# A change to a kernel

A Trainium2 kernel in Tile. Each change is traced through the code before it is run; then its result is given, and at the end why.

## The inputs

From the reference program:

~~~python
D_MODEL = 1024
BATCH = 1
SEQ = 512
DEPTH = 1
CHUNK = 64
QBLOCK = 128
SB_HEADS = 8
SB_HEAD_DIM = 64
SB_WIDTH = SB_HEADS * SB_HEAD_DIM
HG_HEADS = 8
HG_KDIM = 64
HG_VDIM = 64
HG_WIDTH = HG_HEADS * HG_KDIM
HG_VWIDTH = HG_HEADS * HG_VDIM
N_BRANCHES = 2
N_GROUPS = 4
EXPERTS_PER_GROUP = 4
N_EXPERTS = N_GROUPS * EXPERTS_PER_GROUP
TOP_K_INNER = 2
D_EXPERT = 512
IN_COLS = 3 * SB_WIDTH + 2 * HG_WIDTH + 2 * HG_VWIDTH + N_BRANCHES * D_MODEL
EPS = 1e-6
MEM_LEN = 256
RET_HEADS = 8
RET_DK = 64
RET_DV = 64
RET_CHUNK = 128
RET_WIDTH = RET_HEADS * RET_DV
RET_THETA_BASE = 10000.0
DIFF_HEADS = 4
DIFF_DQK = 64
DIFF_DV = 2 * DIFF_DQK
DIFF_WIDTH = DIFF_HEADS * DIFF_DV
Q_BLOCK = 128
MIX_WIDTH = RET_WIDTH + DIFF_WIDTH
RET_QK_COLS = RET_HEADS * RET_DK
DIFF_QK_COLS = DIFF_HEADS * 2 * DIFF_DQK
IN_SIZES = (RET_QK_COLS, RET_QK_COLS, RET_WIDTH, RET_WIDTH, DIFF_QK_COLS, DIFF_QK_COLS, DIFF_WIDTH)
XATTN_HEADS = 4
XATTN_DH = D_MODEL // XATTN_HEADS
def setup_inputs(seed=0):
    out = dict(first_inputs(seed))
    for name, value in second_inputs(seed + 1).items():
        if name != "x":
            out[name + "_2"] = value
    return out
def setup_inputs(seed=0):
    import zlib
    import numpy as np
    out = dict(_drawn_inputs(seed))
    spreads = {}
    factors = {'hg_norm_g': 3.816,
     'b_router_group': 3.286,
     'b_router_expert': 4.951,
     'diff_q_gain_2': 5.593,
     'diff_k_gain_2': 4.491,
     'diff_subln_2': 6.119,
     'group_scale_2': 4.301,
     'norm_x_2': 8.0,
     'norm_mem_2': 8.0,
     'xq_gain_2': 8.0,
     'xk_gain_2': 8.0,
     'norm_ffn_2': 13.956}
    for name, (base, spread) in spreads.items():
        noise = np.random.default_rng([zlib.crc32(name.encode()), seed]).standard_normal(out[name].shape)
        drawn = base * np.exp(spread * noise) if base else spread * noise
        out[name] = __import__('jax').numpy.asarray(drawn.astype(out[name].dtype))
    for name, factor in factors.items():
        out[name] = (out[name] * factor).astype(out[name].dtype)
    return out
~~~

## The kernel

This version passes the check below. Parts that the changes do not touch are left out, as marked.

~~~python
import math
from contextlib import ExitStack
import numpy as np
import concourse.bass as bass
import concourse.tile as tile
from concourse import mybir
F32 = mybir.dt.float32
F32R = mybir.dt.float32r
BF = mybir.dt.bfloat16
U8 = mybir.dt.uint8
I32 = mybir.dt.int32
AF = mybir.ActivationFunctionType
OP = mybir.AluOpType
AX = mybir.AxisListType.X
PSUM = bass.MemoryType.PSUM
DRAM = bass.MemoryType.DRAM
D = 1024
S = 512
NT = 4
EPS = 1e-6
NEG = -1e30
NEXP = 16
HID = 2816
CAP = 96
OVER = 10
NSL = 12
NRX = 8
NRX2 = 12
def shape_constants():
# ... lines 30 to 32 left out
    f32 = np.float32
    c["ident"] = (p == f).astype(f32)
    c["ones64"] = (p // 64 == f // 64).astype(f32)
    c["tri"] = (p >= f).astype(f32)
# ... lines 37 to 44 left out
    c["eid"] = np.broadcast_to(np.arange(16)[None, :], (128, 16)).astype(f32)
    names = ["ident", "ones64", "tri", "strict", "neg_sb", "neg_df", "slot", "tok", "eid", "spare"]
    off, o = {}, 0
    for n in names:
# ... lines 49 to 66 left out
    lev = np.ascontiguousarray(np.concatenate(masks, 1), dtype=f32)
    return {"c_small": small, "c_big": big, "c_mask": lev}, off
CONSTS, OFF = shape_constants()
def bcast_row(ap, n):
    return bass.AP(tensor=ap.tensor, offset=ap.offset, ap=[[0, 128], [1, n]])
def body(tc, a, out):
    nc = tc.nc
    V, A, T, G = nc.vector, nc.scalar, nc.tensor, nc.gpsimd
    es = ExitStack()
    def pool(name, bufs, side=None, space=None, stack=None):
        kw = {}
        if side:
            kw["side"] = side
        if space is not None:
            kw["space"] = space
        return (stack or es).enter_context(tc.tile_pool(name=name, bufs=bufs, **kw))
    def order(later, earlier):
        tc.add_manual_dep(later.ins, earlier.ins.name,
                          mybir.DependencyInfo(mybir.DependencyClass.NoSync, mybir.DependencyReason.DATA),
                          reason="order")
    cp = pool("cp", 1)
    sp = pool("sp", 2)
    wp = pool("wp", 1)
    hp = pool("hp", 1)
    ps = pool("ps", 1, space=PSUM)
    dp = pool("dp", 1, space=DRAM)
    banks = [ExitStack(), None]
    def four_banks(name, pairs=0):
        banks[0].close()
        banks[1] = (pool(name, 1, space=PSUM, stack=banks[0]), 4 - 2 * pairs, pairs)
    four_banks("at0")
    def psum(tag, name="ps"):
        if tag == "at":
            return banks[1][0].tile([128, 512], F32, name=name, tag="at", bufs=banks[1][1])
        return ps.tile([128, 512], F32, name=name, tag=tag, bufs=2)
    def psum2(tag="at2"):
        return banks[1][0].tile([128, 2, 512], F32, name=tag, tag=tag, bufs=banks[1][2])
    def new_hT():
        return (hp.tile([128, 8, S], F32R, name="hTh"), hp.tile([128, 8, S], F32R, name="hTl"))
    x_in = a["x"][0]
    st1 = ExitStack()
    jp = pool("j1", 2, side="right", stack=st1)
    ini = ExitStack()
    ip = pool("ip", 1, side="right", stack=ini)
    csm = ip.tile([128, CONSTS["c_small"].shape[1]], F32, name="csm")
    def gain_row(n):
        g = sp.tile([128, D], F32, name="gain", bufs=1)
        nc.scalar.dma_start(g, bcast_row(a[n], D))
        return g
    xin = [jp.tile([128, D], F32, name="xin", bufs=4) for _ in range(NT)]
    g1 = sp.tile([128, D], F32, name="gain", bufs=1)
    nc.sync.dma_start(xin[0], x_in[0:128, :])
    nc.sync.dma_start(g1, bcast_row(a["ln1_g"], D))
    nc.scalar.dma_start(csm[:, :128], a["c_small"][:, :128])
    raw0 = []
    for t in range(1, NT):
        nc.sync.dma_start(xin[t], x_in[t * 128:(t + 1) * 128, :])
        if t > 1:
            raw0.append(wp.tile([128, 8, 128], F32, name="wraw", tag="wraw", bufs=3))
            c0 = 2048 + (t - 2) * 128
            nc.sync.dma_start(raw0[-1], a["w_in"][0][:, c0:c0 + 128].rearrange("(k p) c -> p k c", p=128))
    nc.sync.dma_start(csm[:, 128:], a["c_small"][:, 128:])
    def cs(n):
        o, w = OFF[n]
        return csm[:, o:o + w]
    epsc = cp.tile([128, 1], F32, name="epsc")
    V.memset(epsc, EPS)
    onec = cp.tile([128, 1], F32, name="onec")
    V.memset(onec, 1.0)
    def ln_exp_tables():
        return tc.keep_in_program_order(A.preload_act_table_set("natural_log_exp_and_others"))
    ln_exp_tables()
    ident = cp.tile([128, 128], F32, name="ident")
    V.tensor_copy(ident, cs("ident"))
    CE = 1024
    def split(src, nk, ncol, raw=None, after=None, new=None, tags=(("whi", 4), ("wlo", 4))):
        if raw is not None:
            w = raw
        else:
            w = new(nk, ncol) if new else wp.tile([128, nk, ncol], F32, name="wraw", tag="wraw", bufs=3)
            nc.sync.dma_start(w, src)
        hi, lo = (wp.tile([128, nk, ncol], F32R, name=t, tag=t, bufs=n) for t, n in tags)
        i1 = A.copy(hi, w)
        i2 = V.tensor_sub(lo, w, hi.bitcast(F32))
        if after:
            order(i1, after[0])
            order(i2, after[1])
        last_split[:] = [i1, i2]
        return hi, lo
    last_split = []
    def load(w2, k0, nk, c0, ncol, after=None, new=None):
        return split(w2[k0 * 128:(k0 + nk) * 128, c0:c0 + ncol].rearrange("(k p) c -> p k c", p=128), nk, ncol,
                     after=after, new=new)
    def parts(x):
        return [q if isinstance(q, list) else [q[:, k, :] for k in range(q.shape[1])] for q in x]
    def mm3(o, lh, ll, rh, rl, first, last):
        T.matmul(o, lh, rh, start=first, stop=False)
        T.matmul(o, lh, rl, start=False, stop=False)
        T.matmul(o, ll, rh, start=False, stop=last)
    def ws(w2, nk, c0, ntile, x, n, evac, lead=0, raws=()):
        xh, xl = parts(x)
        per = CE // (nk * 128)
        got = []
        for j in range(ntile):
            if j % per == 0:
                if j // per < len(raws):
                    got = [split(None, nk, per * 128, raws[j // per])]
                else:
                    got = [load(w2, 0, nk, c0 + j * 128, min(per, ntile - j) * 128)]
            wh, wl = got[0]
            cc = slice((j % per) * 128, (j % per) * 128 + 128)
            if j < lead:
                if j == 0:
                    firsts = []
                o = psum("mm")
                firsts.append((o, wh, wl, cc))
                if j == lead - 1:
                    for hf in range(2):
                        t0, t1 = hf * n // 2, (hf + 1) * n // 2
                        for o, wh, wl, cc in firsts:
                            for k in range(nk):
                                mm3(o[:, t0:t1], wh[:, k, cc], wl[:, k, cc], xh[k][:, t0:t1], xl[k][:, t0:t1],
                                    k == 0, k == nk - 1)
                    for i, f in enumerate(firsts):
                        evac(i, f[0][:, :n])
                continue
            o = psum("mm")
            for k in range(nk):
                mm3(o[:, :n], wh[:, k, cc], wl[:, k, cc], xh[k][:, :n], xl[k][:, :n], k == 0, k == nk - 1)
            evac(j, o[:, :n])
    def ts(w2, nk, c0, ntok, x, evac, by_token=True, tag="mm", after=None, korder=None, new=None):
        xh, xl = parts(x)
        kk = CE // 512
        ks = korder or list(range(0, nk, kk))
        def part(o, w, k0, t):
            wh, wl = w
            for k in range(kk):
                mm3(o, xh[k0 + k][:, t * 128:(t + 1) * 128], xl[k0 + k][:, t * 128:(t + 1) * 128],
                    wh[:, k, :], wl[:, k, :], k0 == ks[0] and k == 0, k0 == ks[-1] and k == kk - 1)
        if by_token:
            ch = [load(w2, k0, kk, c0, 512, after, new) for k0 in ks]
            for t in range(ntok):
                o = psum(tag)
                for k0, w in zip(ks, ch):
                    part(o, w, k0, t)
                evac(t, o)
        else:
            o = [psum(tag[t] if isinstance(tag, list) else tag) for t in range(ntok)]
            for k0 in ks:
                w = load(w2, k0, kk, c0, 512, after, new)
                for t in range(ntok):
                    part(o[t], w, k0, t)
            for t in range(ntok):
                evac(t, o[t])
    def hilo(hi, lo, src):
        A.copy(hi, src)
        last_lo[:] = [V.tensor_sub(lo, src, hi.bitcast(F32))]
    last_lo = []
    def normed(xrow, g, p, pre=None):
        ss = sp.tile([128, 1], F32, name="ss", bufs=4)
        lr = sp.tile([128, 1], F32, name="lnr", bufs=4)
        q = sp.tile([128, 1], F32, name="rstd", bufs=4)
        j = p.tile([128, D], F32, name="hn", bufs=2)
        if pre is None:
            A.activation(j, xrow, AF.Square, accum_out=ss)
        else:
            A.activation(j[:, 512:], xrow[:, 512:], AF.Square, accum_out=ss)
        A.activation(lr, ss, AF.Ln, bias=epsc if pre is None else pre, scale=1.0 / D)
        A.activation(q, lr, AF.Exp, scale=-0.5)
        h = p.tile([128, D], F32, name="hn", bufs=2)
        for c in (0, 512):
            V.scalar_tensor_tensor(h[:, c:c + 512], xrow[:, c:c + 512], q, g[:, c:c + 512], op0=OP.mult, op1=OP.mult)
        return h
    def half_ss(xrow, p):
        ss = sp.tile([128, 1], F32, name="ss", bufs=4)
        j = p.tile([128, 512], F32, name="hj", bufs=1)
        A.activation(j, xrow[:, :512], AF.Square, accum_out=ss)
        pre = sp.tile([128, 1], F32, name="pre", bufs=4)
        V.tensor_scalar(pre, ss, 1.0 / D, EPS, op0=OP.mult, op1=OP.add)
        return pre
    def transposed(h, t, put, tag="tp"):
        for c0 in (0, 4):
            o = psum(tag).rearrange("p (c t) -> p c t", c=4)
            for c in range(4):
                T.transpose(o[:, c, :], h[:, (c0 + c) * 128:(c0 + c + 1) * 128], ident)
            put(c0, t, o)
    def put_hT(hT):
        def f(c0, t, o):
            hilo(hT[0][:, c0:c0 + 4, t * 128:(t + 1) * 128], hT[1][:, c0:c0 + 4, t * 128:(t + 1) * 128], o)
        return f
    def rms_bcast(m, n, p, w=S, rbufs=2, name="rb"):
        q = p.tile([128, S], F32, name=name, bufs=rbufs)[:, :w]
        A.activation(q, m, AF.Ln, bias=epsc, scale=1.0 / n)
        A.activation(q, q, AF.Exp, scale=-0.5)
        return q
    def sums(tag, ones, *sq):
        w = sq[0].shape[1]
        m = psum2()[:, 0, :w] if tag == "at2" else psum(tag)[:, :w]
        for i, q in enumerate(sq):
            T.matmul(m, ones, q, start=(i == 0), stop=(i == len(sq) - 1))
        return m
    hT = new_hT()
    for t in range(NT):
        transposed(normed(xin[t], g1, jp), t, put_hT(hT))
    ones64r = cp.tile([128, 128], F32R, name="ones64r")
    order(V.tensor_copy(ones64r, cs("ones64")), last_lo[0])
    ones64 = ones64r.bitcast(F32)
    eid = cp.tile([128, 16], F32, name="eid")
    order(V.tensor_copy(eid, cs("eid")), last_lo[0])
    spare = cp.tile([128, 1], F32, name="spare")
    order(V.tensor_copy(spare, cs("spare")), last_lo[0])
    rows = ip.tile([128, 128], F32, name="rows")
    G.memset(rows, 0.0)
    RO = {}
    r = 0
    for n, cnt in (("hg_norm_g", 4), ("hg_lb_logits", 8), ("group_scale_2", 8), ("xq_gain_2", 2),
                   ("xk_gain_2", 2), ("diff_subln_2", 1)):
        RO[n] = r
        ap = a[n]
        nc.gpsimd.dma_start(rows[r:r + cnt, :], bass.AP(tensor=ap.tensor, offset=ap.offset, ap=[[128, cnt], [1, 128]]))
        r += cnt
    for n in ("diff_q_gain_2", "diff_k_gain_2"):
        RO[n] = r
        ap = a[n]
        nc.gpsimd.dma_start(rows[r:r + 1, :], bass.AP(tensor=ap.tensor, offset=ap.offset, ap=[[0, 1], [0, 2], [1, 64]]))
        r += 1
    pr = psum("tp")
    T.transpose(pr[:, :128], rows, ident)
    cols = cp.tile([128, 128], F32, name="cols")
    order(V.tensor_copy(cols, pr[:, :128]), last_lo[0])
    def col(n, i=0):
        return cols[:, RO[n] + i:RO[n] + i + 1]
    identb = cp.tile([128, 128], BF, name="identb")
    order(V.tensor_copy(identb, ident), last_lo[0])
    negsb = cp.tile([128, 128], BF, name="negsb")
    order(V.tensor_copy(negsb, cs("neg_sb")), last_lo[0])
    negdf = cp.tile([128, 128], F32, name="negdf")
    order(V.tensor_copy(negdf, cs("neg_df")), last_lo[0])
    strictb = cp.tile([128, 128], BF, name="strictb")
    order(V.tensor_copy(strictb, cs("strict")), last_lo[0])
    slotb = cp.tile([128, 128], BF, name="slotb")
    order(V.tensor_copy(slotb, cs("slot")), last_lo[0])
    tokb = cp.tile([128, NT, 3], BF, name="tokb")
    order(V.tensor_copy(tokb, cs("tok").rearrange("p (b c) -> p b c", c=3)), last_lo[0])
    onesb = cp.tile([128, 128], BF, name="onesb")
    G.memset(onesb, 1.0)
    tri = cp.tile([128, 128], F32R, name="tri")
    order(V.tensor_copy(tri, cs("tri")), last_lo[0])
    onesr = cp.tile([128, 128], F32R, name="onesr")
    order(V.tensor_copy(onesr, onesb), last_lo[0])
    onesf = onesr.bitcast(F32)
    lo_ = RO["hg_lb_logits"]
    l0, l1 = cols[:, lo_:lo_ + 4], cols[:, lo_ + 4:lo_ + 8]
    lbt = cp.tile([128, 5, 4], F32, name="lbt")
# ... lines 321 to 327 left out
    V.tensor_mul(lb, le0, lmx)
    V.tensor_scalar(oml, lb, -1.0, 1.0, op0=OP.mult, op1=OP.add)
    lv = ip.tile([128, 4, 64], F32, name="lv")
    nc.gpsimd.dma_start(lv, bcast_row(a["diff_lambda_2"], 256).rearrange("p (i d) -> p i d", i=4))
    lp = ip.tile([128, 2, 64], F32, name="lp")
    lv2 = lv.rearrange("p (i j) d -> p i j d", j=2)
    order(V.tensor_mul(lp, lv2[:, :, 0, :], lv2[:, :, 1, :]), last_lo[0])
    ls = cp.tile([128, 2], F32, name="ls")
    V.reduce_sum(ls, lp, axis=AX)
    A.activation(ls, ls, AF.Exp)
    lam = cp.tile([128, 1], F32, name="lam")
    V.scalar_tensor_tensor(lam, ls[:, 0:1], 0.2, ls[:, 1:2], op0=OP.add, op1=OP.subtract)
    gdf = cp.tile([128, 4], F32, name="gdf")
    V.tensor_scalar(gdf, cols[:, RO["group_scale_2"] + 4:RO["group_scale_2"] + 8], col("diff_subln_2"), 1.0 - 0.2,
                    op0=OP.mult, op1=OP.mult)
    gq8 = cp.tile([128, 1], F32, name="gq8")
    V.tensor_scalar(gq8, col("diff_q_gain_2"), 0.125, None, op0=OP.mult)
    ini.close()
    st1.close()
    at = ExitStack()
    yp = pool("yp", 1, stack=at)
    yhg = [yp.tile([128, 4, S], F32R, name=f"yhg{i}") for i in range(2)]
    ysb = [yp.tile([128, 4, S], F32R, name=f"ysb{i}") for i in range(2)]
    slp = pool("slp", 1, stack=at)
    mask = yp.tile([128, S], F32, name="mask")
    G.memset(mask[:, 128:], 0.0)
    V.tensor_copy(mask[:, :128], negsb)
    def slot(name):
        return slp.tile([128, S], F32, name=name, tag="sl", bufs=NSL)
    def slots2(name):
        return slp.tile([128, 2, S], F32, name=name, tag="sl2", bufs=4)
# ... lines 359 to 361 left out
    segf = hg.tile([128, S], F32, name="lf", bufs=1)
    nc.scalar.dma_start(segf, a["c_big"][:, 0:S])
    seg = hg.tile([128, S], BF, name="seg")
    V.tensor_copy(seg, segf)
    mk = hg.tile([128, 5, 8, 64], U8, name="mk")
    mf = hg.tile([128, S], F32, name="lf", bufs=1)[:, :320]
# ... lines 368 to 370 left out
    hgt = hg.tile([128, 4, S], F32, name="hgt")
    def ev_f(t, o):
        s = slot("hk")
        hk[t] = s
        A.activation(s, o, AF.Sigmoid)
        V.tensor_scalar(s, s, oml[:, t:t + 1], lb[:, t:t + 1], op0=OP.mult, op1=OP.add)
    def ev_q(t, o):
        hqq[t] = slots2("hq")
        for h in range(2):
            q = hqq[t][:, h, :]
            hq[2 * t + h] = q
            G.memset(q[64 - 64 * h:128 - 64 * h, :], 0.0)
            A.activation(q[64 * h:64 * h + 64, :], o[64 * h:64 * h + 64, :], AF.Silu)
    def ev_g(t, o):
        A.copy(hgt[:, t, :], o)
    def ev_i(t, o):
        hv[t] = slot("hv")
        A.copy(hv[t], o)
    ws(w_in, 8, 2048, 4, hT, S, ev_f, lead=2, raws=raw0)
    ws(w_in, 8, 1536, 4, hT, S, ev_q)
    pre_le = ln_exp_tables()
    for t in range(4):
        lf = hg.tile([128, S], F32, name="lf", bufs=1)
        order(A.activation(lf, hk[t], AF.Ln), pre_le)
        hc[t] = slot("hc")
        V.tensor_tensor_scan(hc[t], seg, lf, 0.0, op0=OP.mult, op1=OP.add)
        V.tensor_scalar(hk[t], hk[t], -1.0, 1.0, op0=OP.mult, op1=OP.add)
    ts(w_in, 8, 2560, 4, hT, ev_i)
    ws(w_in, 8, 3072, 4, hT, S, ev_g)
    order(A.activation(hgt.rearrange("p t s -> p (t s)"), hgt.rearrange("p t s -> p (t s)"), AF.Silu), pre_le)
    ln_exp_tables()
    KT = [hg.tile([128, S], F32, name=f"KT{i}") for i in range(2)]
    QT = [hg.tile([128, 2, 256], F32, name=f"QT{i}") for i in range(2)]
    ST = [hg.tile([128, 3, 128], F32, name=f"ST{i}") for i in range(2)]
    for z in KT + QT + ST:
        G.memset(z, 0.0)
    def halves(ap, m):
        return ap.rearrange("p (g h i) -> p g h i", h=2, i=m)
    def blocks(ap):
        return ap.rearrange("p (b t) -> p b t", b=4)
    turn = [0]
    def hgrn_pair(t):
        std = hg.tile([128, 2, 4, 128], F32, name="std", bufs=2)
        cum, k = hc[t], hk[t]
        tot = [cum[:, b * 128 + 127:b * 128 + 128] for b in range(4)]
        for h in range(2):
            o = blocks(psum("at"))
            for b in range(4):
                T.matmul(o[:, b, :], k[:, b * 128:(b + 1) * 128], hq[2 * t + h][:, b * 128:(b + 1) * 128],
                         start=True, stop=True)
            V.tensor_mul(std[:, h], o, ident[:, None, :].to_broadcast([128, 4, 128]))
        for lev, m in enumerate((1, 2, 4, 8, 16, 32, 64)):
            i = turn[0] % 2
            turn[0] += 1
            K_, Q_ = KT[i], QT[i]
            ng = S // (2 * m)
            cv = halves(cum, m)
            e = hg.tile([128, S], F32, name="e", bufs=2)
            ev = halves(e, m)
            if m > 1:
# ... lines 431 to 434 left out
                V.tensor_mul(halves(K_, m)[:, :, 0, :], halves(k, m)[:, :, 0, :], ev[:, :, 0, :])
            else:
                V.tensor_sub(ev[:, :, 1, :], cv[:, :, 1, :], cv[:, :, 0, :])
                A.activation(ev[:, :, 1, :], ev[:, :, 1, :], AF.Exp)
                V.tensor_copy(halves(K_, m)[:, :, 0, :], halves(k, m)[:, :, 0, :])
            V.tensor_mul(Q_.rearrange("p h (g i) -> p h g i", i=m),
                         hqq[t].rearrange("p h (g two i) -> p h g two i", two=2, i=m)[:, :, :, 1, :],
                         ev[:, None, :, 1, :].to_broadcast([128, 2, ng, m]))
            o = psum("at").rearrange("p (h t) -> p h t", h=2)
            for b in range(4):
                T.matmul(o[:, :, b * 64:(b + 1) * 64], K_[:, b * 128:(b + 1) * 128], Q_[:, :, b * 64:(b + 1) * 64],
                         start=True, stop=True)
            if m <= 8:
                V.copy_predicated(halves(std.rearrange("p h b t -> p (h b t)"), m)[:, :, 1, :],
                                  mk[:, lev].rearrange("p b (g i) -> p (b g) i", i=m),
                                  o.rearrange("p h (g i) -> p (h g) i", i=m))
            else:
                sv = std.rearrange("p h b t -> p (h b) t")
                ob = o.rearrange("p h (b t) -> p (h b) t", b=4)
# ... lines 454 to 458 left out
        e = hg.tile([128, S], F32, name="e", bufs=2)
# ... lines 460 to 463 left out
        dec = hg.tile([128, 2, 1], F32, name="dec", bufs=2)
        A.activation(dec, blocks(cum)[:, 1:3, 127:128], AF.Exp)
        e = hg.tile([128, S], F32, name="e", bufs=2)
        A.activation(e[:, 0:384], cum[:, 128:512], AF.Exp)
        qd = hg.tile([128, 384], F32, name="qd", bufs=1)
        for h in range(2):
            p_ = slice(64 * h, 64 * h + 64)
            V.tensor_mul(qd[p_, :], hq[2 * t + h][p_, 128:512], e[p_, 0:384])
        kp = psum("at")[:, 0:384]
        for b in range(3):
            T.transpose(kp[:, b * 128:(b + 1) * 128], K_[:, b * 128:(b + 1) * 128], ident)
        kt = hg.tile([128, 384], F32, name="kt", bufs=1)
        A.copy(kt, kp)
        kv = blocks(psum("at"))
        for b in range(3):
            T.matmul(kv[:, b, :], kt[:, b * 128:(b + 1) * 128], hv[b][:, t * 128:(t + 1) * 128], start=True, stop=True)
        for b in range(3):
            for h in range(2):
                p_ = slice(64 * h, 64 * h + 64)
                if b == 0:
                    V.tensor_copy(st[p_, 0, p_], kv[p_, 0, p_])
                else:
                    V.scalar_tensor_tensor(st[p_, b, p_], st[p_, b - 1, p_], dec[p_, b - 1, :], kv[p_, b, p_],
                                           op0=OP.mult, op1=OP.add)
        o = psum("tp")
        for b in range(4):
            cc = slice(b * 128, (b + 1) * 128)
# ... lines 491 to 495 left out
        sq = hg.tile([128, S], F32, name="sq", bufs=1)
        A.activation(sq, o, AF.Square)
        rb = rms_bcast(sums("at", ones64, sq), 64, hg, rbufs=1)
        y = hg.tile([128, S], F32, name="sq", bufs=1)
        V.scalar_tensor_tensor(y, o, col("hg_norm_g", t), rb, op0=OP.mult, op1=OP.mult)
        V.tensor_mul(y, y, hgt[:, t, :])
        hilo(yhg[0][:, t, :], yhg[1][:, t, :], y)
# ... lines 503 to 505 left out
    def ev_sq(t0):
        def f(t, o):
            sq_[t0 + t] = slot("sq")
            A.activation(sq_[t0 + t], o, AF.Copy, scale=0.125)
        return f
    def ev_sk(t0):
        def f(t, o):
            sk_[t0 + t] = slot("sk")
            last_sk[:] = [A.copy(sk_[t0 + t], o)]
        return f
    def ev_sv(t, o):
        sv_[t] = slot("sv")
        A.copy(sv_[t], o)
    last_sk = []
    ts(w_in, 8, 1024, 4, hT, ev_sv)
    for t in range(4):
        ws(w_in, 8, t * 128, 1, hT, S, ev_sq(t))
        ws(w_in, 8, 512 + t * 128, 1, hT, S, ev_sk(t))
    hgst.close()
    sbst = ExitStack()
# ... lines 526 to 529 left out
    def sb_pair(t):
        y = psum("tp", name="ysbp")
        z, ph, pl = {}, {}, {}
        for j in (3, 2, 1, 0):
            c0, n = 128 * j, S - 128 * j
            o = psum2("sc")[:, :, :n]
            for h in range(2):
                T.matmul(o[:, h], sk_[t][hs[h], c0:c0 + 128], sq_[t][hs[h], c0:], start=True, stop=True)
            z[j] = sb.tile([128, 2, n], F32, name=f"z{j}", bufs=2 if j > 1 else 1)
            V.tensor_add(z[j], o, mask[:, None, :n].to_broadcast([128, 2, n]))
            ph[j], pl[j] = (sb.tile([128, 2, n], F32R, name=f"p{q}{j}", bufs=2 if j > 1 else 1) for q in "hl")
            e = sb.tile([128, 2, S], F32, name="ea", bufs=2)[:, :, :n]
# ... lines 542 to 545 left out
            hilo(ph[j], pl[j], e)
            o = psum2("run")[:, :, :n]
            for h in range(2):
                for i in range(j, 4):
                    m = tri if i == j else onesr
                    oo = o[:, h, (i - j) * 128:]
                    T.matmul(oo, m, ph[i][:, h], start=(i == j), stop=False)
# ... lines 553 to 564 left out
    def ev_gate(key):
        def f(t, o):
            if key == "s":
                if t % 2 == 0:
                    gtp[0] = slots2("gt")
                gt[key, t] = gtp[0][:, t % 2, :]
            else:
                gt[key, t] = slot("gt")
            order(A.copy(gt[key, t], o), last_sk[0])
        return f
    ws(w_in, 8, 3584, 8, hT, S, ev_gate("s"))
    ws(w_in, 8, 4608, 8, hT, S, ev_gate("h"))
    sbst.close()
    kvst = ExitStack()
    kvp = pool("kvp", 1, side="right", stack=kvst)
    knT = kvp.tile([128, 8, 256], F32, name="knT")
    xst1 = ExitStack()
    xp = pool("xp", 1, side="right", stack=xst1)
    xr = xp.tile([128, NT, D], F32, name="xr")
# ... lines 584 to 589 left out
    def sig(key, t):
        return order(A.activation(gt[key, t], gt[key, t], AF.Sigmoid), last_exp[0])
    def ev_b1(c):
        def f(t, o):
            tm[t] = gp.tile([128, S], F32, name="tm", bufs=3)
            V.tensor_mul(tm[t], o, gt["s", c + t])
        return f
    def ev_b2(c):
        def f(t, o):
            q = gt["h", c + t]
            V.tensor_mul(q, o, q)
            V.tensor_add(tm[t], tm[t], q)
            hilo(mg[0][:, c + t, :], mg[1][:, c + t, :], tm[t])
        return f
# ... lines 604 to 610 left out
    gst.close()
    at.close()
    def residual_product(w2, xT, p, then, tag="at", korder=None):
        pre = {}
        def ev0(t, o):
            V.tensor_add(xr[:, t, :512], xr[:, t, :512], o)
            pre[t] = half_ss(xr[:, t, :], p)
        def ev1(t, o):
            V.tensor_add(xr[:, t, 512:], xr[:, t, 512:], o)
            then(t, pre[t])
        ts(w2, 8, 0, 4, xT, ev0, by_token=False, tag=tag, korder=korder)
        ts(w2, 8, 512, 4, xT, ev1)
    est = ExitStack()
    mtp = pool("mtp", 1, stack=est)
    mT = (mtp.tile([128, 8, 256], F32R, name="mTh"), mtp.tile([128, 8, 256], F32R, name="mTl"))
# ... lines 626 to 628 left out
    for t in range(2):
        q = mn.tile([128, D], F32, name="min", bufs=2)
        nc.scalar.dma_start(q, a["mem_2"][0][t * 128:(t + 1) * 128, :])
        transposed(normed(q, gm_, mn), t, put_hT(mT))
    mnst.close()
    rk = pool("rk", 1, stack=est)
    rxp = pool("rxp", 1, stack=est)
    nx_ = [0]
    def raw_x(nk, ncol):
        i = nx_[0] % (NRX + NRX2 + 3)
        nx_[0] += 1
        if i < NRX:
            return rxp.tile([128, nk, ncol], F32, name="rx", tag="rx", bufs=NRX)
        if i >= NRX + NRX2:
            return wp.tile([128, nk, ncol], F32, name="wraw", tag="wraw", bufs=3)
        return ep.tile([128, nk, ncol], F32, name="rx2", tag="rx2", bufs=NRX2)
# ... lines 645 to 647 left out
    xn_d = dp.tile([S + 128, D], F32, name="xn_d")
    xa_d = dp.tile([S + 128, D], F32, name="xa_d")
    zz = rp.tile([128, D], F32, name="hn", bufs=2)
# ... lines 651 to 653 left out
    wr = rp.tile([128, 8, 20], F32, name="wr")
    nc.scalar.dma_start(wr[:, :, 0:4], a["w_router_group"][0].rearrange("(k p) c -> p k c", p=128))
    nc.scalar.dma_start(wr[:, :, 4:20], a["w_router_expert"][0].rearrange("(k p) c -> p k c", p=128))
    br = rp.tile([20, 1], F32, name="br")
    nc.scalar.dma_start(br[0:4, :], a["b_router_group"].rearrange("o c -> c o"))
    nc.scalar.dma_start(br[4:20, :], a["b_router_expert"].rearrange("o c -> c o"))
    L = rk.tile([128, NT, 20], F32, name="L")
    def route_block(t, pre):
        nc.gpsimd.dma_start(xa_d[t * 128:(t + 1) * 128, :], xr[:, t, :])
        h = normed(xr[:, t, :], g2, rp, pre)
        nc.gpsimd.dma_start(xn_d[t * 128:(t + 1) * 128, :], h)
        tT = rp.tile([128, 8, 128], F32, name="tT", bufs=2)
        def put(c0, t_, o):
            A.copy(tT[:, c0:c0 + 4, :], o)
        transposed(h, t, put)
        pl_ = psum("at")
        for k in range(8):
            T.matmul(pl_[:20, :128], wr[:, k, :], tT[:, k, :], start=(k == 0), stop=(k == 7))
        lgT = rp.tile([20, 128], F32, name="lgT", bufs=2)
        V.tensor_scalar(lgT, pl_[:20, :128], br, None, op0=OP.add)
        pq = psum("at")
        T.transpose(pq[:, :20], lgT, ident[:20, :20])
        V.tensor_copy(L[:, t, :], pq[:, :20])
    residual_product(a["w_out"][0], mg, rp, route_block)
    nt_ = [0]
    def rt(shape):
        nt_[0] += 1
        return rk.tile([128] + shape, F32, name=f"rt{nt_[0]}")
    def place(v):
        c = rt([NT, 4, 4])
        V.tensor_tensor(c, v[:, :, None, :].to_broadcast([128, NT, 4, 4]),
                        v[:, :, :, None].to_broadcast([128, NT, 4, 4]), op=OP.is_gt)
        for j in range(1, 4):
            V.tensor_tensor(c[:, :, j, :j], v[:, :, :j], v[:, :, j:j + 1].to_broadcast([128, NT, j]), op=OP.is_ge)
        r = rt([NT, 4])
        V.reduce_sum(r, c, axis=AX)
        return r
    gl, el = L[:, :, 0:4], L[:, :, 4:20]
    og = rt([NT, 4])
    V.tensor_scalar(og, place(gl), 0.0, None, op0=OP.is_equal)
# ... lines 694 to 698 left out
    def of_group(q, o_):
        V.tensor_mul(q.rearrange("p b (g j) -> p b g j", g=4), og[:, :, :, None].to_broadcast([128, NT, 4, 4]),
                     o_[:, :, None, :].to_broadcast([128, NT, 4, 4]))
    both = rt([NT, 4])
    V.tensor_scalar(both, pl, 1.5, None, op0=OP.is_lt)
    oab = rk.tile([128, NT, 16], BF, name="oab")
    of_group(oab, both)
    pk = psum("at")
    for b in range(NT):
        for c in range(b):
            T.matmul(pk[:, b * 16:(b + 1) * 16], onesb, oab[:, c, :], start=(c == 0), stop=False)
        T.matmul(pk[:, b * 16:(b + 1) * 16], strictb, oab[:, b, :], start=(b == 0), stop=True)
    rank = pk[:, :64].rearrange("p (b e) -> p b e", b=NT)
    mrank = rt([NT, 16])
    V.scalar_tensor_tensor(mrank, rank, 1.0, oab, op0=OP.add, op1=OP.mult)
    V.tensor_scalar(mrank, mrank, -1.0, None, op0=OP.add)
    gm = rt([NT])
    V.reduce_max(gm, gl, axis=AX)
# ... lines 717 to 720 left out
    V.reduce_sum(wgrp, gd, axis=AX)
# ... lines 722 to 724 left out
        V.tensor_scalar(o_, pl, float(i), None, op0=OP.is_equal)
# ... lines 726 to 730 left out
        V.reduce_sum(mm_[i], m_, axis=AX)
# ... lines 732 to 735 left out
    V.tensor_scalar(den, dd, 1.0, None, op0=OP.add)
# ... lines 737 to 744 left out
    tw = rk.tile([128, NT, 16, 6], BF, name="tw")
# ... lines 746 to 751 left out
    idx = rk.tile([CAP, NEXP], I32, name="idx")
    wsl = rk.tile([CAP, NEXP], F32, name="wsl")
    def slots_of(pi, n, ix, w):
        pis = rk.tile([CAP, n, 6], F32, name="pis", bufs=2)
        V.tensor_copy(pis, pi)
        q = rk.tile([CAP, n], F32, name="piq", bufs=2)
        V.tensor_scalar(q, pis[:, :, 2], -1.0, 1.0, op0=OP.mult, op1=OP.add)
        V.scalar_tensor_tensor(q, q, spare[:CAP, :], pis[:, :, 0], op0=OP.mult, op1=OP.add)
        V.scalar_tensor_tensor(ix, pis[:, :, 1], 128.0, q, op0=OP.mult, op1=OP.add)
        V.tensor_add(q, pis[:, :, 3], pis[:, :, 4])
        V.tensor_add(w, q, pis[:, :, 5])
    def find_slots(e0, ne=4):
        pi = psum("tp")[:CAP, :6 * ne].rearrange("p (e c) -> p e c", c=6)
        for e in range(ne):
            for b in range(NT):
                eq = rk.tile([128, CAP], BF, name="eqs", bufs=8)
                V.tensor_scalar(eq, slotb[:, :CAP], mrank[:, b, e0 + e:e0 + e + 1], None, op0=OP.is_equal)
                T.matmul(pi[:, e, :], eq, tw[:, b, e0 + e, :], start=(b == 0), stop=(b == NT - 1))
        slots_of(pi, ne, idx[:, e0:e0 + ne], wsl[:, e0:e0 + ne])
    find_slots(0, 2)
    find_slots(2, 2)
    pc = psum("at")
    for b in range(NT):
        T.matmul(pc[:, :16], onesb, oab[:, b, :], start=(b == 0), stop=(b == NT - 1))
# ... lines 776 to 779 left out
    V.tensor_scalar(nov, cnt, float(CAP), None, op0=OP.is_gt)
    for lim in range(2 * CAP, S, CAP):
        V.tensor_scalar(tmp, cnt, float(lim), None, op0=OP.is_gt)
        V.tensor_add(nov, nov, tmp)
    ovi = rt([16])
    V.tensor_tensor_scan(ovi, onesf[:, :16], nov, 0.0, op0=OP.mult, op1=OP.add)
    ovb = rt([16])
    V.tensor_sub(ovb, ovi, nov)
    nov_i = rk.tile([128, 1], I32, name="nov_i")
# ... lines 789 to 792 left out
    def ev_k(t, o):
        A.copy(knT[:, t, :], o)
        q = rk.tile([128, 256], F32, name="ksq", bufs=3)
        A.activation(q, o, AF.Square)
        kraw[t] = q
        if t % 2:
            rb = rk.tile([128, 256], F32, name="krb", bufs=2)
            A.activation(rb, sums("tp", onesf, kraw[t - 1], q), AF.Ln, bias=epsc, scale=1.0 / 256)
            A.activation(rb, rb, AF.Exp, scale=-0.5)
            for i in range(2):
                kn = knT[:, t - 1 + i, :]
                V.scalar_tensor_tensor(kn, kn, col("xk_gain_2", i), rb, op0=OP.mult, op1=OP.mult)
    def ev_v(c0):
        def f(t, o):
            A.copy(mv[:, t, c0:c0 + 512], o)
        return f
    ws(a["xkv_2"][0], 8, 0, 8, mT, 256, ev_k)
    ep_st = ExitStack()
    ep = pool("ep", 1, side="right", stack=ep_st)
    XG = hp.tile([128, 4, D], F32, name="XG", tag="hTh")
    XT = hp.tile([128, 4, 8, CAP], F32R, name="XT", tag="hTl")
    def fetch(ix, i):
        G.indirect_dma_start(out=XG[:CAP, i, :], out_offset=None, in_=xn_d[:, :],
                             in_offset=bass.IndirectOffsetOnAxis(ap=ix, axis=0))
    def prep(j, i):
        xg = XG[:CAP, j, :]
        for c0 in (0, 4):
            o = psum("at")[:, :4 * CAP].rearrange("p (c t) -> p c t", c=4)
            for c in range(4):
                T.transpose(o[:, c, :], xg[:, (c0 + c) * 128:(c0 + c + 1) * 128], ident[:CAP, :CAP])
            hilo(XT[:, 2 * i, c0:c0 + 4, :], XT[:, 2 * i + 1, c0:c0 + 4, :], o)
    def expert(wsrc, ix, wcol, i, then=None):
        yo = XG[:CAP, 2 + i, :]
# ... lines 826 to 828 left out
        for wn in ("w_exp_gate", "w_exp_up"):
            o = psum("mm")[:CAP, :]
            for k0 in range(0, 8, 2):
                wh, wl = wsrc(wn, k0, 2)
                for k in range(2):
                    mm3(o, xh[:, k0 + k, :], xl[:, k0 + k, :], wh[:, k, :], wl[:, k, :], k0 + k == 0, k0 + k == 7)
            gu.append(o)
            if not gu[1:]:
                if then:
                    then()
                step("down")
        act = ep.tile([CAP, 512], F32, name="act", bufs=1)
        last_silu[:] = [A.activation(act, gu[0], AF.Silu)]
        V.tensor_mul(act, act, gu[1])
        ah = ep.tile([128, 4, CAP], F32R, name="ah", bufs=1)
        al = ep.tile([128, 4, CAP], F32R, name="al", bufs=1)
        def turn():
            o = psum("tp")[:, :4 * CAP].rearrange("p (c t) -> p c t", c=4)
            for c in range(4):
                T.transpose(o[:, c, :], act[:, c * 128:(c + 1) * 128], ident[:CAP, :CAP])
            hilo(ah, al, o)
        def down():
            oo = [psum("at")[:CAP, :] for _ in range(2)]
            for k in range(4):
                wh, wl = wsrc("w_exp_down", k, 1)
                for c in range(2):
                    mm3(oo[c], ah[:, k, :], al[:, k, :], wh[:, 0, c * 512:(c + 1) * 512],
                        wl[:, 0, c * 512:(c + 1) * 512], k == 0, k == 3)
            for c in range(2):
                A.activation(yo[:, c * 512:(c + 1) * 512], oo[c], AF.Copy, scale=wcol)
            G.indirect_dma_start(out=xa_d[:, :], out_offset=bass.IndirectOffsetOnAxis(ap=ix, axis=0),
                                 in_=yo, in_offset=None, compute_op=OP.add)
        pending.update(turn=turn, down=down)
    def step(n):
        f = pending.pop(n, None)
        if f:
            f()
    def finish():
        step("turn")
        step("down")
    pending = {}
    last_silu = []
    def static_w(e):
        def f(wn, k0, n):
            if (e, wn, k0) in ready:
                return ready.pop((e, wn, k0))
            return split(None, n, 1024 // n, ahead.pop((e, wn, k0), None) or raw_w(e, wn, k0, n))
        return f
    def raw_w(e, wn, k0, n):
        w = raw_x(n, 1024 // n)
        nc.sync.dma_start(w, a[wn][0, e, k0 * 128:(k0 + n) * 128, :].rearrange("(k p) c -> p k c", p=128))
        return w
    ahead, ready = {}, {}
    def load_ahead(e):
        seq = [(e, wn, k0, 2) for wn in ("w_exp_gate", "w_exp_up") for k0 in range(0, 8, 2)]
        seq += [(e + 1, "w_exp_gate", k0, 2) for k0 in range(0, 8, 2)]
        seq += [(e, "w_exp_down", k0, 1) for k0 in range(4)]
        for e_, wn, k0, n in seq[:NRX + NRX2]:
            ahead[e_, wn, k0] = raw_w(e_, wn, k0, n)
        for e_, wn, k0, n in seq[:3]:
            ready[e_, wn, k0] = split(None, n, 1024 // n, ahead.pop((e_, wn, k0)))
    def further_blocks():
        with tc.If(nb > 0):
            it = rk.tile([128, 1], F32, name="it")
            V.memset(it, 0.0)
            with tc.For_i(0, nb, 1):
                sel = rk.tile([128, 16], F32, name="sel")
                s2 = rk.tile([128, 16], F32, name="s2")
# ... lines 897 to 899 left out
                q3 = rk.tile([128, 3], F32, name="q3")
# ... lines 901 to 904 left out
                V.tensor_sub(q3[:, 1:2], it, q3[:, 1:2])
                V.tensor_scalar(q3[:, 1:2], q3[:, 1:2], float(CAP), float(CAP), op0=OP.mult, op1=OP.add)
                ms = rk.tile([128, NT, 16], F32, name="ms")
                V.tensor_mul(ms, mrank, sel[:, None, :].to_broadcast([128, NT, 16]))
                mb = rk.tile([128, NT], F32, name="mb")
                V.reduce_sum(mb, ms, axis=AX)
                V.tensor_scalar(mb, mb, q3[:, 1:2], None, op0=OP.subtract)
                two = rk.tile([128, NT, 6], F32, name="two")
# ... lines 913 to 915 left out
                twb = rk.tile([128, NT, 6], BF, name="twb")
                V.tensor_copy(twb, two)
                pi = psum("tp")[:CAP, :6]
                for b in range(NT):
                    eq = rk.tile([128, CAP], BF, name="eqs", bufs=8)
                    V.tensor_scalar(eq, slotb[:, :CAP], mb[:, b:b + 1], None, op0=OP.is_equal)
                    T.matmul(pi, eq, twb[:, b, :], start=(b == 0), stop=(b == NT - 1))
                ixo = rk.tile([CAP, 1], I32, name="ixo")
                wso = rk.tile([CAP, 1], F32, name="wso")
                slots_of(pi.rearrange("p (o c) -> p o c", o=1), 1, ixo, wso)
                ei = rk.tile([128, 1], I32, name="ei")
                V.tensor_copy(ei, q3[:, 0:1])
                er = nc.values_load(ei[0:1, 0:1], min_val=0, max_val=NEXP - 1)
                def dyn_w(wn, k0, n):
                    return split(a[wn][0, bass.ds(er, 1), k0 * 128:(k0 + n) * 128, :].rearrange(
                        "o (k p) c -> p (o k) c", p=128), n, 1024 // n, tags=(("wraw", 3), ("wraw", 3)))
                fetch(ixo, 0)
# ... lines 933 to 945 left out
        def then(e=e):
            if e + 1 < NEXP:
                prep((e + 1) % 2, (e + 1) % 2)
            if e + 2 < NEXP:
                fetch(idx[:, e + 2:e + 3], e % 2)
# ... lines 951 to 954 left out
    ep_st.close()
    order(ln_exp_tables(), last_silu[0])
    mvp = pool("mvp", 1, side="right", stack=kvst)
    mv = mvp.tile([128, 2, D], F32, name="mv")
    aft = list(last_split)
    for c0 in (0, 512):
        ts(a["xkv_2"][0], 8, 1024 + c0, 2, mT, ev_v(c0), by_token=False, tag="tp" if c0 else "mm", after=aft,
           new=lambda nk, ncol: rxp.tile([128, nk, ncol], F32, name="rx", tag="rx", bufs=NRX))
# ... lines 963 to 965 left out
    gn = cb.tile([128, D], F32, name="gain2", bufs=1)
    nc.scalar.dma_start(gn, bcast_row(a["norm_mix_2"], D))
    x2_d = dp.tile([S, D], F32, name="x2_d")
    hT = new_hT()
    for t in range(NT):
        xv = cb.tile([128, D], F32, name="xv", bufs=4)
        nc.gpsimd.dma_start(xv, xa_d[t * 128:(t + 1) * 128, :])
        x2 = normed(xv, gf, cb)
        nc.gpsimd.dma_start(x2_d[t * 128:(t + 1) * 128, :], x2)
        transposed(normed(x2, gn, cb), t, put_hT(hT))
    cst.close()
    est.close()
# ... lines 978 to 980 left out
    def slot2(name, dt=F32):
        return mp.tile([128, S], dt, name=name, tag="s2", bufs=15)
    tst = ExitStack()
    tb = pool("tb", 1, side="right", stack=tst)
    def tmp_(name, bufs):
        return tb.tile([128, S], F32, name=name, tag=name, bufs=bufs)
    four_banks("at1", 2)
    def pair_(name, bufs):
        return tb.tile([128, 2, S], F32, name=name, tag=name, bufs=bufs)
    w2 = a["w_in_2"][0]
    dqn, dkn, dvn = {}, {}, {}
    def sq_sums(tag, ones, o, name):
        q = tmp_(name, 1)
        A.activation(q, o, AF.Square)
        hl = [tb.tile([128, S], F32R, name=name + n, bufs=2 if name == "sq" else 1) for n in "hl"]
        hilo(*hl, q)
        return sums(tag, ones, *hl)
    def qk_norm(o):
        raw = tmp_("raw", 4)
        V.tensor_copy(raw, o)
        return raw, rms_bcast(sq_sums("tp", ones64r, o, "sq"), 64, tb)
    def ev_dq(c):
        def f(t, o):
            raw, rb = qk_norm(o)
            dqn[c + t] = slot2("dq")
            V.scalar_tensor_tensor(dqn[c + t], raw, gq8, rb, op0=OP.mult, op1=OP.mult)
        return f
    def ev_dk(c):
        def f(t, o):
            raw, rb = qk_norm(o)
            dkn[c + t] = slot2("dk")
            V.scalar_tensor_tensor(dkn[c + t], raw, col("diff_k_gain_2"), rb, op0=OP.mult, op1=OP.mult)
        return f
    def ev_dv(t, o):
        dvn[t] = slot2("dv")
        A.copy(dvn[t], o)
    def diff_head(h):
        oT = psum("tp")
        for i in range(4):
            n = 128 * (i + 1)
            o = psum2()
            for m in range(2):
                ms = slice(64 * m, 64 * m + 64)
                T.matmul(o[:, m, :n], dqn[h][ms, i * 128:(i + 1) * 128], dkn[h][ms, :n], start=True, stop=True)
            V.tensor_add(o[:, :, n - 128:n], o[:, :, n - 128:n], negdf[:, None, :].to_broadcast([128, 2, 128]))
            st = sp.tile([128, 2, 3], F32, name="dmx", bufs=4)
            V.reduce_max(st[:, :, 0], o[:, :, :n], axis=AX)
            V.tensor_scalar(st[:, :, 0], st[:, :, 0], -1.0, None, op0=OP.mult)
            pp = pair_("pp", 3)[:, :, :n]
            for m in range(2):
                A.activation(pp[:, m], o[:, m, :n], AF.Exp, bias=st[:, m, 0:1], accum_out=st[:, m, 1:2])
            V.reciprocal(st[:, :, 2], st[:, :, 1])
            V.tensor_scalar(pp[:, 1], pp[:, 1], st[:, 1, 2:3], lam, op0=OP.mult, op1=OP.mult)
            V.scalar_tensor_tensor(pp[:, 0], pp[:, 0], st[:, 0, 2:3], pp[:, 1], op0=OP.mult, op1=OP.subtract)
            pt = o[:, 0, :n]
            for j in range(i + 1):
                T.transpose(pt[:, j * 128:(j + 1) * 128], pp[:, 0, j * 128:(j + 1) * 128], ident)
            aT = tmp_("aT", 2)[:, :n]
            A.copy(aT, pt)
# ... lines 1040 to 1043 left out
        y = tmp_("hsq", 1)
        V.scalar_tensor_tensor(y, oT, gdf[:, h:h + 1], rb, op0=OP.mult, op1=OP.mult)
        for i in range(2):
            mx[i][4 + h] = mp.tile([128, S], F32R, name="mxd", tag="mxd", bufs=8)
        hilo(mx[0][4 + h], mx[1][4 + h], y)
    ts(w2, 8, 3072, 4, hT, ev_dv)
    for c in (0, 2):
        ws(w2, 8, 2048 + c * 128, 2, hT, S, ev_dq(c))
        ws(w2, 8, 2560 + c * 128, 2, hT, S, ev_dk(c))
        for h in (c, c + 1):
            diff_head(h)
    tabs = tb.tile([128, 3, S], F32, name="tabs")
# ... lines 1056 to 1059 left out
    def ev_rv(t, o):
        rv[t] = slot2("rv")
        A.copy(rv[t], o)
    def ev_rg(t, o):
        rg[t] = slot2("rg")
        A.copy(rg[t], o)
    def rotated(o, scale):
        raw = tmp_("raw", 4)
        A.activation(raw, o, AF.Copy, scale=scale)
        sw = tmp_("sw", 2)
        for g in range(4):
            src = g ^ 1
            nc.scalar.dma_start(sw[g * 32:(g + 1) * 32, :], raw[src * 32:(src + 1) * 32, :])
        V.tensor_mul(raw, raw, ct)
        V.tensor_mul(sw, sw, st_)
        return raw, sw
    def ev_rq(c):
        def f(t, o):
            raw, sw = rotated(o, 1.0)
            rq[c + t] = slot2("rq")
            V.tensor_add(rq[c + t], raw, sw)
        return f
    def ev_rk(c):
        def f(t, o):
            raw, sw = rotated(o, 0.125)
            rk_[c + t] = slot2("rk")
            V.tensor_add(rk_[c + t], raw, sw)
        return f
# ... lines 1088 to 1125 left out
    xr = xp.tile([128, NT, D], F32, name="xr2")
    for t in range(NT):
        nc.gpsimd.dma_start(xr[:, t, :], x2_d[t * 128:(t + 1) * 128, :])
    def normed_product(w, xT, gname, korder=None):
        g = gain_row(gname)
        st = ExitStack()
        p = pool("nx", 1, side="right", stack=st)
        hT_ = new_hT()
        def then(t, pre):
            transposed(normed(xr[:, t, :], g, p, pre), t, put_hT(hT_))
        residual_product(w, xT, p, then, ["mm", "mm", "tp", "tp"], korder)
        st.close()
        return hT_
    hT = normed_product(a["w_out_2"][0], mx, "norm_x_2", [4, 6, 0, 2])
# ... lines 1140 to 1142 left out
    oT = (xa.tile([128, 8, S], F32R, name="xoh"), xa.tile([128, 8, S], F32R, name="xol"))
    qn = {}
    vh, vl = (xa.tile([128, 2, D], F32R, name=n) for n in ("vh", "vl"))
    def xtile(name, bufs, dt=F32):
        return xa.tile([128, S], dt, name=name, bufs=bufs)
    def ev_xq(t, o):
        raw = xtile("xqn", 4)
# ... lines 1150 to 1161 left out
    def x_head(h):
        pts = [psum("at") for _ in range(2)]
        for i2 in range(2):
# ... lines 1165 to 1169 left out
            mx_ = sp.tile([128, 2], F32, name="xmx", bufs=3)
            V.reduce_max(mx_, o, axis=AX)
            V.tensor_scalar(mx_, mx_, -1.0 / 16, None, op0=OP.mult)
            sm = sp.tile([128, 2], F32, name="xsm", bufs=3)
            p = xa.tile([128, 2, 256], F32, name="xp_", bufs=2)
# ... lines 1175 to 1196 left out
    hT = normed_product(a["xo_2"][0], oT, "norm_ffn_2")
# ... lines 1198 to 1200 left out
    NH = HID // 128
    aT = (fp.tile([128, NH, S], F32R, name="aTh"), fp.tile([128, NH, S], F32R, name="aTl"))
    sg = {}
    def ev_fg(t, o):
        sg[t] = fp.tile([128, S], F32, name="fsg", bufs=1)
        A.activation(sg[t], o, AF.Silu)
    def ev_fu(c):
        def f(t, o):
            V.tensor_mul(sg[t], sg[t], o)
            hilo(aT[0][:, c + t, :], aT[1][:, c + t, :], sg[t])
        return f
    for c in range(0, NH):
# ... lines 1213 to 1215 left out
        elif c > 1:
            ws(a["w_gate_2"][0], 8, c * 128, 1, hT, S, ev_fg)
            ws(a["w_up_2"][0], 8, c * 128, 1, hT, S, ev_fu(c))
    def ev_out(c0):
        def f(t, o):
            V.tensor_add(xr[:, t, c0:c0 + 512], xr[:, t, c0:c0 + 512], o)
            nc.scalar.dma_start(out[0, t * 128:(t + 1) * 128, c0:c0 + 512], xr[:, t, c0:c0 + 512])
        return f
# ... lines 1224 to 1230 left out
_CONST_NAMES = list(CONSTS)
def build(inputs):
    import concourse.bacc as bacc
    nc = bacc.Bacc("TRN2", target_bir_lowering=False, num_devices=1)
    arrays, args = {}, {}
    for name, arr in list(inputs.items()) + list(CONSTS.items()):
        arr = np.ascontiguousarray(arr)
        arrays[f"in_{name}_dram"] = arr
        args[name] = nc.dram_tensor(f"in_{name}_dram", arr.shape, mybir.dt.from_np(arr.dtype),
                                    kind="ExternalInput").ap()
    out = nc.dram_tensor("out_0_dram", (1, S, D), F32, kind="ExternalOutput").ap()
    with tile.TileContext(nc) as tc:
        body(tc, args, out)
    return nc, arrays
def kernel(**inputs):
    from concourse.bass_utils import run_bass_kernel_spmd
    nc, arrays = build(inputs)
    r = run_bass_kernel_spmd(nc, [arrays], core_ids=[0])
    return r.results[0]["out_0_dram"]
~~~

## The check

Each version is built for the chip and then run in the instruction-level simulator with its race detector on. The run must end, and the outputs must be finite and agree with the reference within bounds. A version can fail by a data race, a semaphore race, a deadlock, NaN or inf, wrong values, a read of memory that it has not written, or a refusal by the build. The simulator fills memory that was never written with NaN and refuses most reads of bytes that still belong to an earlier tile. Tile gives a tile its slot at its first write; tiles of one tag take their slots in the order in which the code first writes them, while other ready work may be reordered; a deadlock over slots is found when the kernel is built.

## Change 1, to the kernel above

~~~diff
--- before.py
+++ after.py
@@ -114,9 +114,9 @@
         nc.scalar.dma_start(g, bcast_row(a[n], D))
         return g
     xin = [jp.tile([128, D], F32, name="xin", bufs=4) for _ in range(NT)]
-    g1 = sp.tile([128, D], F32, name="gain", bufs=1)
+    g1r = ip.tile([1, D], F32, name="g1r")
     nc.sync.dma_start(xin[0], x_in[0:128, :])
-    nc.sync.dma_start(g1, bcast_row(a["ln1_g"], D))
+    nc.scalar.dma_start(g1r, a["ln1_g"])
     nc.scalar.dma_start(csm[:, :128], a["c_small"][:, :128])
     raw0 = []
     for t in range(1, NT):
@@ -125,7 +125,6 @@
             raw0.append(wp.tile([128, 8, 128], F32, name="wraw", tag="wraw", bufs=3))
             c0 = 2048 + (t - 2) * 128
             nc.sync.dma_start(raw0[-1], a["w_in"][0][:, c0:c0 + 128].rearrange("(k p) c -> p k c", p=128))
-    nc.sync.dma_start(csm[:, 128:], a["c_small"][:, 128:])
     def cs(n):
         o, w = OFF[n]
         return csm[:, o:o + w]
@@ -170,7 +169,7 @@
         for j in range(ntile):
             if j % per == 0:
                 if j // per < len(raws):
-                    got = [split(None, nk, per * 128, raws[j // per])]
+                    got = [raws[j // per]]
                 else:
                     got = [load(w2, 0, nk, c0 + j * 128, min(per, ntile - j) * 128)]
             wh, wl = got[0]
@@ -235,7 +234,8 @@
         A.activation(q, lr, AF.Exp, scale=-0.5)
         h = p.tile([128, D], F32, name="hn", bufs=2)
         for c in (0, 512):
-            V.scalar_tensor_tensor(h[:, c:c + 512], xrow[:, c:c + 512], q, g[:, c:c + 512], op0=OP.mult, op1=OP.mult)
+            V.scalar_tensor_tensor(h[:, c:c + 512], xrow[:, c:c + 512], q, g[c // 512] if isinstance(g, list) else g[:, c:c + 512],
+                                     op0=OP.mult, op1=OP.mult)
         return h
     def half_ss(xrow, p):
         ss = sp.tile([128, 1], F32, name="ss", bufs=4)
@@ -244,11 +244,13 @@
         pre = sp.tile([128, 1], F32, name="pre", bufs=4)
         V.tensor_scalar(pre, ss, 1.0 / D, EPS, op0=OP.mult, op1=OP.add)
         return pre
-    def transposed(h, t, put, tag="tp"):
+    def transposed(h, t, put, tag="tp", seen=None):
         for c0 in (0, 4):
             o = psum(tag).rearrange("p (c t) -> p c t", c=4)
             for c in range(4):
-                T.transpose(o[:, c, :], h[:, (c0 + c) * 128:(c0 + c + 1) * 128], ident)
+                i = T.transpose(o[:, c, :], h[:, (c0 + c) * 128:(c0 + c + 1) * 128], ident)
+            if seen is not None:
+                seen[:] = [i]
             put(c0, t, o)
     def put_hT(hT):
         def f(c0, t, o):
@@ -266,8 +268,30 @@
             T.matmul(m, ones, q, start=(i == 0), stop=(i == len(sq) - 1))
         return m
     hT = new_hT()
+    wz = ip.tile([128, S], BF, name="wz")
+    V.memset(wz, 0.0)
+    wo = psum("mm")
+    one = ip.tile([1, 128], F32, name="one")
+    V.memset(one, 1.0)
+    g1 = [psum("at") for _ in range(2)]
+    for i in range(2):
+        T.matmul(g1[i], one, g1r[:, i * 512:(i + 1) * 512], start=True, stop=True)
+    last_t = []
+    def keep_busy(n):
+        for _ in range(n):
+            i = T.matmul(wo, wz[:, :128], wz, start=True, stop=True)
+            if last_t:
+                order(i, last_t[0])
+    keep_busy(14)
+    early = []
     for t in range(NT):
-        transposed(normed(xin[t], g1, jp), t, put_hT(hT))
+        transposed(normed(xin[t], g1, jp), t, put_hT(hT), seen=last_t)
+        if t < 2:
+            keep_busy((7, 0)[t])
+        if t == 1:
+            early = [split(None, 8, 128, raw) for raw in raw0]
+    raw0 = early
+    nc.scalar.dma_start(csm[:, 128:], a["c_small"][:, 128:])
     ones64r = cp.tile([128, 128], F32R, name="ones64r")
     order(V.tensor_copy(ones64r, cs("ones64")), last_lo[0])
     ones64 = ones64r.bitcast(F32)
~~~

### Trace

1. Diff, in order.
 - `g1` in `sp` tag `gain` is dropped; `g1r` `[1, 1024]` F32 in `ip` is loaded on the scalar queue from `a["ln1_g"]`.
 - The load of `csm[:, 128:]` leaves the sync queue here and returns on the scalar queue after the first norm loop.
 - `ws` takes `got = [raws[j // per]]` without calling `split`.
 - `normed` accepts a list `g`, indexed by `c // 512`.
 - `transposed` gains `seen`, holding its last transpose instruction.
 - New: `wz` (BF16 `[128, 512]`), `one` (`[1, 128]`), both in `ip`; `wo` (PSUM tag `mm`); `g1` as two PSUM `at` tiles; zero matmuls from `keep_busy`; early splits of `raw0`.

2. Does the source of `g1r` fit `[1, 1024]`? The shape of `ln1_g` is not printed. Other parameters of the first program carry a leading depth axis of `DEPTH = 1`: `a["w_in"][0]`, `a["w_out"][0]`, and `a["b_router_group"].rearrange("o c -> c o")`, whose one-dimensional parameter is clearly `[1, n]`. By that layout `ln1_g` is `[1, 1024]`, matching the tile. This stays a small residual risk, since `bcast_row` would have hidden another shape.

3. Is the gain broadcast legal and right? `T.matmul(g1[i], one, g1r[:, i * 512:(i + 1) * 512], start=True, stop=True)` has stationary `[1, 128]` and moving `[1, 512]`, so K = 1, M = 128, N = 512. The output is 512 fp32 values, exactly one 2 KiB bank. Each output row is 1.0 times the gain, one product and no sum. Both operands are plain F32, a pairing the kernel already uses in `T.matmul(o[:, b, :], k[...], hq[...])`. `one` is set by `V.memset(one, 1.0)` and `g1r` by the DMA, both before the matmul in code, and Tile makes the waits.

4. Is the new operand of `scalar_tensor_tensor` allowed? `in0` is `xrow` in SBUF, the scalar is `q` `[128, 1]` in SBUF, `in1` is `g[c // 512]` in PSUM, and the output `h` is in SBUF. The Trainium skill's PSUM page allows VectorE at most one tensor input from PSUM; there is one. For c = 0 the index is 0, for c = 512 it is 1, so columns 0-511 and 512-1023 pair with the right gain half. Other callers pass a tile, not a list, and keep the slice branch.

5. PSUM slots for `at`. `four_banks("at0")` sets `bufs` to 4 - 2*0 = 4. `g1[0]` and `g1[1]` hold two. Before their last reader (`normed` of t = 3) the printed code uses only `tp` (the transposes and `pr`) and `mm`. The next `at` requests are in `hgrn_pair`, later in code, when both are releasable. No cycle over slots arises.

6. PSUM slots for `mm`, two of them. `wo` is first written by the 14 leading matmuls. Trips: t = 0 adds 7 matmuls, t = 1 calls `keep_busy(0)`, t = 2 and 3 none. So 21 writes in all and the last follows t = 0. The first `ws` has `lead=2` and needs two `mm` tiles at once: the first can take the second slot, and the next needs `wo`'s slot, free after the 21st write. That write depends only on `wz` and earlier transposes, so it cannot wait on `ws`. `wo` is never read; every write has `start=True`, so its zeros reach nothing. The next tile in that bank begins with `k == 0` as `start`, clearing the bits.

   One more question is whether `start=True` in `wo` disturbs another live group. It clears only `wo`'s own bank, and two live tiles do not share one.

7. `order(i, last_t[0])`. In the first call `last_t` is empty, so no edge is added. After t = 0 it holds the transpose of c0 = 4, c = 3. The edges point from a later TensorE instruction to an earlier one, thus acyclic. They carry no synchronisation, but no data passes between `wo` and the transpose either. `last_t` is assigned before `keep_busy` is called, and `seen[:]` mutates that same list.

8. Early splits. `raw0` has two entries (t = 2 and 3): `w_in` columns 2048-2175 and 2176-2303. At t = 1, `early` becomes two `(hi, lo)` pairs, each `[128, 8, 128]`, in `whi` and `wlo` slots 0 and 1 of 4. The raw tiles are filled by sync DMAs earlier in code, and `split(None, 8, 128, raw)` skips another load. In `ws`, `per = 1024 // (8 * 128) = 1`; j = 0 takes `raws[0]`, j = 1 `raws[1]`, j = 2 and j = 3 call `load` at columns 2304 and 2432. `wh, wl = got[0]` unpacks the pair. The printed consumer, `ws(w_in, 8, 2048, 4, hT, S, ev_f, lead=2, raws=raw0)`, sees `raw0 = early`.

   Slot pressure: j = 2 and 3 fill the remaining two `whi` slots. The fifth tile, in the next `ws`, needs slot 0, whose readers are the lead matmuls issued at j = 1. Those need `hT`, the two splits and the two `mm` slots of step 6, so they proceed. Any other `raws=` caller in left-out lines is not visible.

9. Does anything read `csm[:, 128:]` before the moved load? In between, the only reader is `V.tensor_copy(ident, cs("ident"))`. `names` starts with `ident`, `off, o = {}, 0` starts at zero, and the table is 128 wide, so it reads columns 0-127, loaded by the remaining scalar DMA. `cs("ones64")` and everything after come behind the new DMA. `shape_constants` is partly left out, but the unchanged split at column 128 served the same reader before. The DMA writes fresh columns, so its place behind ACT work in the code adds no dependency cycle.

10. Space and lifetime. `ip` grows by 4096 + 1024 + 512 = 5632 bytes per partition. At that stage the printed pools hold roughly 44 KiB in `wp`, 32 in `hp`, 24 in `jp`, and some 20 in `cp`, `sp` and `ip`; far under about 208 KiB. `sp`'s `gain` tag still serves `gain_row`. The `ip` tiles' last readers precede `ini.close()`, and `ini` closes before `st1`, in stack order. `wz` is fully written by `V.memset(wz, 0.0)`, so no NaN enters the dummy matmuls.

11. Weighing. The riskiest new access is VectorE's read of the gain from PSUM through all four norm trips; it closes by `g[c // 512]` being the sole PSUM input and by two of four `at` banks staying free of other users. The `mm` slot held by `wo` closes by `(7, 0)[t]`, ending its writes before `ws`. What remains is the unprinted shape of `ln1_g`, which the depth axis supports. The forecast is a pass.

Verdict before the run: it passes the check (chance of passing: 90 in 100).

### Result

The version passed the check. It also gave the right result on a Trainium2 chip.

## Why change 1 passed

A near version deadlocked:

~~~text
DeadlockException: Deadlock detected!
Tile at2_111 (needed by I-112, InstMatmult from kernel.py::277) is waiting for a slot of tag 'at2' (without tag= or offset=, a tile's tag is its name) of pool 'at0'.
Tile gain_3368 (needed by I-3369, InstDMACopy from kernel.py::114) is waiting for a slot of tag 'gain' (without tag= or offset=, a tile's tag is its name) of pool 'sp' (bufs=1); all of that tag's slots are held by gain_3304.
Tile whi_501 (needed by I-503, InstTensorCopy from kernel.py::148) is waiting for a slot of tag 'whi' (without tag= or offset=, a tile's tag is its name) of pool 'wp' (bufs=4); all of that tag's slots are held by whi_183, whi_187, whi_433, whi_467.
[cut]
~~~

From that version to this one:

~~~diff
--- before.py
+++ after.py
@@ -235,5 +235,6 @@
         h = p.tile([128, D], F32, name="hn", bufs=2)
         for c in (0, 512):
-            V.scalar_tensor_tensor(h[:, c:c + 512], xrow[:, c:c + 512], q, g[:, c:c + 512], op0=OP.mult, op1=OP.mult)
+            V.scalar_tensor_tensor(h[:, c:c + 512], xrow[:, c:c + 512], q, g[c // 512] if isinstance(g, list) else g[:, c:c + 512],
+                                     op0=OP.mult, op1=OP.mult)
         return h
     def half_ss(xrow, p):
@@ -273,7 +274,7 @@
     one = ip.tile([1, 128], F32, name="one")
     V.memset(one, 1.0)
-    g1 = psum2().rearrange("p i c -> p (i c)")
+    g1 = [psum("at") for _ in range(2)]
     for i in range(2):
-        T.matmul(g1[:, i * 512:(i + 1) * 512], one, g1r[:, i * 512:(i + 1) * 512], start=True, stop=True)
+        T.matmul(g1[i], one, g1r[:, i * 512:(i + 1) * 512], start=True, stop=True)
     last_t = []
     def keep_busy(n):
~~~

The place most easily broken is the PSUM home of the broadcast gain. `four_banks("at0")` runs with `pairs=0`, so `banks[1]` holds 4 - 2*0 = 4 for tag `at` and 0 for pairs. `g1 = [psum("at") for _ in range(2)]` therefore takes two of four real slots, and the next printed users of `at` come later, in `hgrn_pair`, after the last `normed` of the loop has read the gain.

The near version wrote `g1 = psum2().rearrange("p i c -> p (i c)")`. `psum2` passes `bufs=banks[1][2]`, which is 0 in this pool, so its first write could never get a slot. The message says so: `at2_111`, needed by the matmul I-112, waits for tag `at2` of pool `at0`, and unlike the other two entries it lists no holders. The waits of `gain_3368` and `whi_501` are likely consequences: the norms cannot finish without the gain.

Splitting the gain into two tiles requires the `isinstance(g, list)` branch, where c = 0 and 512 pick `g[0]` and `g[1]`. The instruction then has one PSUM tensor input, `in1`, which the Trainium skill's PSUM page allows for VectorE. The deciding rule, a tag's slot count per pool, comes from the code; the message shows its breach. The run on the chip was right as well.

The trace in hindsight. The forecast was right. Step 5 decided it: it derived the four `at` slots from `four_banks("at0")`, and gave two to `g1`. It did not remark that the same call leaves pairs with 0 slots, which is what the near version met. No step's conclusion is false; step 5 slips in listing `pr` before the last reader of the gain, since the code requests `pr` only after the loop, and as a `tp` tile it does not touch the count for `at`. Step 2 inferred the unprinted shape of `ln1_g`; the build and the correct values settle that the load into `[1, 1024]` works. Step 8 left open other `raws=` callers in left-out lines, and step 9 the left-out part of `shape_constants`; the pass shows neither broke this version. The pool sums of step 10 remain estimates beyond the 5632 added bytes.

To carry over. When a change takes a PSUM tile through a helper whose `bufs` is set by the currently open pool, evaluate that count at the point of the call: a tag with 0 slots deadlocks in the build.
